# A change to a kernel

A Trainium2 kernel in Tile. Each change is traced through the code before it is run; then its result is given, and at the end why.

## The inputs

From the reference program:

~~~python
D_MODEL = 1024
BATCH = 1
SEQ = 256
DEPTH = 1
D_MIX = D_MODEL
RET_HEADS = 4
RET_DK = 128
RET_DV = 128
RET_CHUNK = 128
NSA_HEADS = 8
NSA_KV_GROUPS = 2
NSA_HPG = NSA_HEADS // NSA_KV_GROUPS
NSA_DH = 64
CMP_LEN = 32
CMP_STRIDE = 16
CMP_HID = 256
SEL_BLOCK = 64
SEL_TOPN = 16
WINDOW = 512
Q_BLOCK = 128
FORCED_SCORE = 1e9
ROPE_THETA = 10000.0
PEER_HEADS = 8
PEER_NKEYS = 128
PEER_EXPERTS = PEER_NKEYS * PEER_NKEYS
PEER_TOPK = 16
PEER_DQ = 256
PEER_DHALF = PEER_DQ // 2
PEER_TOK_BLOCK = 128
NORM_EPS = 1e-6
KV_COLS = NSA_KV_GROUPS * NSA_DH
IN_SPLITS = (RET_HEADS * RET_DK, RET_HEADS * RET_DK, RET_HEADS * RET_DV, RET_HEADS * RET_DV,
             NSA_HEADS * NSA_DH, KV_COLS, KV_COLS, KV_COLS, KV_COLS, KV_COLS, KV_COLS,
             NSA_HEADS * 3)
IN_COLS = sum(IN_SPLITS)
kernel_name = "hymba_retention_nsa_peer_block"
_drawn_inputs = setup_inputs
def setup_inputs(seed: int = 0) -> dict:
    key = jax.random.key(seed)
    ks = jax.random.split(key, 24)
    L = DEPTH
    def nrm(k, shape, s):
        return jax.random.normal(k, shape, jnp.float32) * s
    return {
        "x": nrm(ks[0], (BATCH, SEQ, D_MODEL), 1.0),
        "c": nrm(ks[1], (BATCH, D_MODEL), 1.0),
        "w_ada": nrm(ks[2], (L, D_MODEL, 6 * D_MODEL), 0.5 * D_MODEL ** -0.5),
        "b_ada": nrm(ks[3], (L, 6 * D_MODEL), 0.02),
        "g_norm_mix": 1.0 + nrm(ks[4], (L, D_MODEL), 0.02),
        "w_in": nrm(ks[5], (L, D_MODEL, IN_COLS), D_MODEL ** -0.5),
        "pe_cmp_k": nrm(ks[6], (L, CMP_LEN, NSA_DH), 0.1),
        "pe_cmp_v": nrm(ks[7], (L, CMP_LEN, NSA_DH), 0.1),
        "w_cmp_k1": nrm(ks[8], (L, CMP_LEN * NSA_DH, CMP_HID), (CMP_LEN * NSA_DH) ** -0.5),
        "b_cmp_k1": nrm(ks[9], (L, CMP_HID), 0.02),
        "w_cmp_k2": nrm(ks[10], (L, CMP_HID, NSA_DH), CMP_HID ** -0.5),
        "w_cmp_v1": nrm(ks[11], (L, CMP_LEN * NSA_DH, CMP_HID), (CMP_LEN * NSA_DH) ** -0.5),
        "b_cmp_v1": nrm(ks[12], (L, CMP_HID), 0.02),
        "w_cmp_v2": nrm(ks[13], (L, CMP_HID, NSA_DH), CMP_HID ** -0.5),
        "w_out": nrm(ks[14], (L, D_MIX, D_MODEL), D_MIX ** -0.5),
        "g_norm_ffn": 1.0 + nrm(ks[15], (L, D_MODEL), 0.02),
        "w_peer_q": nrm(ks[16], (L, D_MODEL, PEER_HEADS * PEER_DQ), D_MODEL ** -0.5),
        "peer_subkeys": nrm(ks[17], (L, PEER_HEADS, 2, PEER_NKEYS, PEER_DHALF), PEER_DHALF ** -0.5),
        "peer_down": nrm(ks[18], (L, PEER_EXPERTS, D_MODEL), D_MODEL ** -0.5),
        "peer_up": nrm(ks[19], (L, PEER_EXPERTS, D_MODEL), PEER_HEADS ** -0.5),
        "g_norm_final": 1.0 + nrm(ks[20], (D_MODEL,), 0.02),
    }
def setup_inputs(seed=0):
    import zlib
    import numpy as np
    out = dict(_drawn_inputs(seed))
    spreads = {}
    factors = {'b_ada': 3.115,
     'g_norm_mix': 7.646,
     'pe_cmp_k': 8.0,
     'pe_cmp_v': 7.506,
     'w_cmp_k1': 3.452,
     'b_cmp_k1': 8.0,
     'w_cmp_k2': 3.434,
     'b_cmp_v1': 40.92,
     'g_norm_ffn': 6.632,
     'g_norm_final': 8.257}
    for name, (base, spread) in spreads.items():
        noise = np.random.default_rng([zlib.crc32(name.encode()), seed]).standard_normal(out[name].shape)
        drawn = base * np.exp(spread * noise) if base else spread * noise
        out[name] = __import__('jax').numpy.asarray(drawn.astype(out[name].dtype))
    for name, factor in factors.items():
        out[name] = (out[name] * factor).astype(out[name].dtype)
    return out
~~~

## The kernel

This version passes the check below. Parts that the changes do not touch are left out, as marked.

~~~python
import math
from contextlib import ExitStack
import numpy as np
import concourse.bass as bass
import concourse.tile as tile
from concourse import mybir
from concourse.masks import make_identity
import concourse._compat as _compat
def _warn_once_fixed(msg, *args, **kwargs):
    pass
_compat.warn_once_per_call_stack = _warn_once_fixed
_compat.log.warn_once_per_call_stack = _warn_once_fixed
try:
    bass.log.warn_once_per_call_stack = _warn_once_fixed
except Exception:
    pass
F32 = mybir.dt.float32
F32R = mybir.dt.float32r
BF = mybir.dt.bfloat16
F16 = mybir.dt.float16
I32 = mybir.dt.int32
U32 = mybir.dt.uint32
AF = mybir.ActivationFunctionType
ALU = mybir.AluOpType
AX = mybir.AxisListType
PSUM = bass.MemoryType.PSUM
DRAM = bass.MemoryType.DRAM
P = 128
T = 256
D = 1024
KC = D // P
EPS = 1e-6
NEG = -1e30
TINY = float(np.finfo(np.float32).tiny)
NT = 128
WSC = 32768.0
RAW = 3
HB = 4
LB = 4
PRAW = 3
CQ = 1.7
CD = 1.15
GATE = 28
EARLY = 5
NF1 = 3
NF2 = 1
FAFTER = False
SPL = 1
CT = 1.1
AFTER = ("top",)
NCAND = 50
CAND = [(0, 0, 1, 16), (16, 1, 2, 8), (24, 2, 3, 5), (29, 3, 4, 4), (33, 4, 5, 3), (36, 5, 8, 2), (42, 8, 16, 1)]
def build(tc, I, out, dbg=None, stop=None):
    nc = tc.nc
    dbg = dbg or {}
    es = ExitStack()
    order = {"on": set()}
    class Ordered:
        def __init__(self, eng, name):
            self.eng, self.name = eng, name
        def __getattr__(self, name):
            fn = getattr(self.eng, name)
            def call(*a, **kw):
                i = fn(*a, **kw)
                if self.name in order["on"]:
                    tc.stamp_issue_order_token(i.ins, "start")
                return i
            return call
    V, S, G, PE = Ordered(nc.vector, "V"), Ordered(nc.scalar, "S"), nc.gpsimd, Ordered(nc.tensor, "PE")
    Q = Ordered(nc.sync, "Q")
    uid = [0]
    def mk(pool, shape, dt, tag, bufs=None):
        uid[0] += 1
        kw = {} if bufs is None else {"bufs": bufs}
        return pool.tile(list(shape), dt, tag=tag, name=f"{tag}_{uid[0]}", **kw)
    def dump(name, ap):
        if name in dbg:
            nc.gpsimd.dma_start(dbg[name], ap)
    def f(t):
        return t.bitcast(F32)
    pers = es.enter_context(tc.tile_pool(name="pers", bufs=1))
    stream = es.enter_context(tc.tile_pool(name="stream", bufs=3))
    psp = {}
    NB = {"S": 2, "T": 2, "C": 2, "O": 2, "acc": 4, "dn": 2, "w": 2}
    def psum_pool(name):
        if "es" in psp:
            psp["es"].close()
        psp["es"] = ExitStack()
        psp["p"] = psp["es"].enter_context(tc.tile_pool(name=name, bufs=1, space=PSUM, reuse_waits="tile"))
    psum_pool("ps1")
    dpool = es.enter_context(tc.tile_pool(name="dpool", bufs=1, space=DRAM))
    def bank(tag):
        return mk(psp["p"], (P, 512), F32, tag, bufs=NB[tag])
    ident = mk(pers, (P, P), F32, "ident")
    make_identity(nc, ident)
    x2d = mk(dpool, (P, 2, D), F32, "x2d")
    ga2d = mk(dpool, (1, D), F32, "ga2d")
    csd = mk(dpool, (1, D), F32, "csd")
    raws, splits, last = {}, {}, {}
    def load(key, src, shape=(P, D)):
        tag, bufs = {"A": ("rawA", 2), "B": ("rawB", 2), "wk": ("praw", PRAW), "wv": ("praw", PRAW)}.get(key[0], ("raw", RAW))
        r = mk(stream, (P, D), F32, tag, bufs=bufs)
        n = int(np.prod(shape[1:]))
        v = r[:, :n]
        if len(shape) == 3:
            v = v.rearrange("p (a b) -> p a b", a=shape[1])
        last["load"] = Q.dma_start(v, src)
        raws[key] = (r, n)
    def split(key, n=None):
        r, n = raws.pop(key)
        h = mk(stream, (P, D), F32R, "H", bufs=HB)
        l = mk(stream, (P, D), F32R, "L", bufs=LB)
        S.activation(h[:, :n], r[:, :n], AF.Copy)
        last["L"] = V.tensor_tensor(l[:, :n], r[:, :n], f(h[:, :n]), op=ALU.subtract)
        splits[key] = (h, l)
    def mm(o, a, b, start, stop):
        PE.matmul(o, a, b, start=start, stop=stop)
    def mm3(o, aH, aL, bH, bL, start, stop):
        PE.matmul(o, aH, bH, start=start, stop=False)
        PE.matmul(o, aH, bL, start=False, stop=False)
        PE.matmul(o, aL, bH, start=False, stop=stop)
    def rstd_of(pool, ss, n, inv, tag):
        v = mk(pool, (P, n), F32, tag + "v")
        V.tensor_scalar(v, ss, inv, EPS, op0=ALU.mult, op1=ALU.add)
# ... lines 125 to 129 left out
        V.tensor_tensor(t, y, y, op=ALU.mult)
        V.tensor_tensor(t, t, v, op=ALU.mult)
        V.tensor_scalar(t, t, -0.5, 1.5, op0=ALU.mult, op1=ALU.add)
        V.tensor_tensor(y, y, t, op=ALU.mult)
# ... lines 134 to 141 left out
        S.activation(s, u, AF.Sqrt, scale=1.0 / D)
# ... lines 143 to 146 left out
        V.scalar_tensor_tensor(t, y, u, y, op0=ALU.mult, op1=ALU.mult)
# ... lines 148 to 150 left out
    pp = pre.enter_context(tc.tile_pool(name="pp", bufs=1))
    early = ExitStack()
    pe_ = early.enter_context(tc.tile_pool(name="pe", bufs=1))
    wk = early.enter_context(tc.tile_pool(name="wk", bufs=2))
# ... lines 155 to 158 left out
    def table(func, dep=None):
        t = mk(pers, (P, 1), F32, "tinyo", bufs=2)
        S.activation(t, tiny if dep is None else dep, func, scale=0.0)
# ... lines 162 to 169 left out
    for tt in range(2):
        Q.dma_start(xn[:, tt, :], I["x"][tt * P:(tt + 1) * P, :])
    adar = {}
    def load_ada(j):
        r = mk(pp, (P, D), F32, "adaraw", bufs=4)
        Q.dma_start(r, I["wadaT"][j])
        adar[j] = r
    load_ada(KC)
    load_ada(0)
    def row_bcast(dst, src, c0, tag="S", copy=lambda o, i: S.activation(o, i, AF.Copy)):
        for hf in range(2):
            b = bank(tag)
            for q in range(4):
                j = c0 + hf * 4 + q
                mm(b[:, q * P:(q + 1) * P], src[:, j:j + 1].to_broadcast([P, P]), ident, True, True)
            copy(dst[:, hf * 512:(hf + 1) * 512], b)
    cs = mk(pp, (P, D), F32, "cs")
    th = mk(pp, (P, KC), F32, "th")
    S.activation(th, ccol, AF.Tanh, scale=0.5)
    V.scalar_tensor_tensor(th, th, 1.0, ccol, op0=ALU.add, op1=ALU.mult)
# ... lines 190 to 195 left out
    acc = mk(pers, (P, 48), F32, "acc")
    mod = mk(pers, (P, 48), F32, "mod")
    mcol = mk(pp, (P, 2, KC), F32, "mcol")
    def ada(j):
        if j not in adar:
            load_ada(j)
        w = adar.pop(j)
        V.scalar_tensor_tensor(w, w, 0.5, cs, op0=ALU.mult, op1=ALU.mult, accum_out=acc[:, j:j + 1])
    def ada_mod(a, b):
        V.tensor_tensor(mod[:, a:b], acc[:, a:b], badaT[:, a:b], op=ALU.add)
    def ada_m(n, a, b):
        s0 = (1 if n == 0 else 4) * KC
        V.scalar_tensor_tensor(mcol[:, n, a:b], mod[:, s0 + a:s0 + b], 1.0, gcols[:, n, a:b], op0=ALU.add, op1=ALU.mult)
    rest = [2 * KC + k for k in range(KC)] + [4 * KC + k for k in range(KC)] + [3 * KC + k for k in range(KC)]
    def filler(n=1):
        for _ in range(n):
            if rest:
                with (tc.issue_after(last["L"].ins) if FAFTER else ExitStack()):
                    ada(rest.pop(0))
    ss = mk(pp, (P, 2), F32, "ss")
    xT = mk(pe_, (P, KC, T), F32, "xT")
    for tt in range(2):
# ... lines 218 to 228 left out
    V.tensor_tensor(t1, r1, r1, op=ALU.mult)
    V.scalar_tensor_tensor(t1, t1, -0.5, v1, op0=ALU.mult, op1=ALU.mult)
    V.scalar_tensor_tensor(r1, t1, 1.5, r1, op0=ALU.add, op1=ALU.mult)
    dg1 = []
    for tt in range(2):
# ... lines 234 to 237 left out
    def x_product(i):
        b = bank("OC"[i // 2]).rearrange("p (a b) -> p a b", a=2)
        for kk in range(2):
            k = 2 * i + kk
            for tt in range(2):
                mm(b[:, kk, tt * P:(tt + 1) * P], xn[:, tt, k * P:(k + 1) * P], dg1[tt], True, True)
        return b
    def x_copy(i, b):
        S.activation(xT[:, 2 * i:2 * i + 2, :], b, AF.Copy)
# ... lines 247 to 252 left out
    NCB = 792
    def load_k(k):
        for j in (KC + k, k):
            if j not in adar:
                load_ada(j)
        load(("A", k), I["win_A"][k])
        load(("B", k), I["win_B"][k], (P, NCB))
    def m_col(k):
        V.tensor_scalar(mcol[:, 0, k:k + 1], acc[:, KC + k:KC + k + 1], gcols[:, 0, k:k + 1], gb[:, k:k + 1],
                        op0=ALU.mult, op1=ALU.add)
    highs = {}
    def a_high(k):
        r, _ = raws.pop(("A", k))
        h = mk(stream, (P, D), F32R, "H", bufs=HB)
        S.activation(h, r, AF.Copy)
        highs[k] = (r, h)
# ... lines 269 to 300 left out
        V.tensor_tensor(aL, ra, f(aH), op=ALU.subtract)
        V.tensor_tensor(hL[:, k, :], hs, f(hH[:, k, :]), op=ALU.subtract)
        rb, _ = raws.pop(("B", k))
# ... lines 304 to 331 left out
    G.affine_select(negv, negv, pattern=[[0, 4], [-1, P]], compare_op=ALU.is_ge, fill=NEG, base=0,
                    channel_multiplier=1)
    G.tensor_copy(negm, negv)
    def rope(dst, src, tab, tt, nh, dh, v=0):
        ro = mk(wk, (P, 2, 512), F32, "sq", bufs=2)
        t1, t2 = ro[:, 0, :], ro[:, 1, :]
# ... lines 338 to 352 left out
    def c_split(c, i):
        if ("C", c, i) not in raws:
            load(("C", c, i), I["win_C"][c, i])
        split(("C", c, i))
    def half(c, post, nf=0):
        o = [bank("C"), bank("C")]
        for i in range(4):
# ... lines 360 to 370 left out
        return o
    def rope_r(src, tt):
        rn = mk(wk, (P, 512), F32, "rn", bufs=3)
        rope(rn, src, ropeR, tt, 4, 128)
        return rn
    def rope_rT(dst, rn, tt):
        b = bank("T")
        for q in range(4):
            PE.transpose(b[:, q * P:(q + 1) * P], rn[:, q * P:(q + 1) * P], ident)
        S.activation(dst[:, :, tt * P:(tt + 1) * P], b.rearrange("p (a b) -> p a b", a=4), AF.Copy)
    def kn_rope(tt):
        rope(kn[:, tt, :], pk[tt][:, :384], ropeN, tt, 6, 64)
        S.activation(vcn[:, tt, :], pk[tt][:, 384:], AF.Copy)
# ... lines 384 to 387 left out
    for tt in range(2):
# ... lines 389 to 434 left out
    for tt in range(2):
# ... lines 436 to 446 left out
    for tt in range(2):
# ... lines 448 to 456 left out
        for tt in range(2):
# ... lines 458 to 488 left out
        V.tensor_tensor(w, u, u, op=ALU.mult)
        V.tensor_scalar(w, w, 0.044715, 1.0, op0=ALU.mult, op1=ALU.add)
        V.tensor_tensor(w, w, u, op=ALU.mult)
        S.activation(w, w, AF.Tanh, scale=math.sqrt(2.0 / math.pi))
        V.tensor_scalar(w, w, 1.0, 0.5, op0=ALU.add, op1=ALU.mult)
        V.tensor_tensor(hid, w, u, op=ALU.mult)
# ... lines 495 to 522 left out
        bv = b[:, :P].rearrange("p (g h c) -> p g h c", g=2, h=4)
# ... lines 524 to 529 left out
        V.tensor_reduce(m, s, axis=AX.X, op=ALU.max)
# ... lines 531 to 533 left out
        V.tensor_reduce(m, s, axis=AX.X, op=ALU.add)
        V.tensor_scalar(m, m, TINY, None, op0=ALU.max)
# ... lines 536 to 548 left out
        heads = (0, 1)
        mx = mk(wk, (P, 4), F32, "a_mx", bufs=3)
        sm = mk(wk, (P, 4), F32, "a_sm", bufs=3)
        tq = slice(tt * P, (tt + 1) * P)
# ... lines 553 to 594 left out
    def attn_pv(tt, p, res, pcT, ob):
        n = 2 * (tt + 1)
        for i in range(n + 1):
            for g in range(2):
                o = ob[g * 64:(g + 1) * 64, p * P:(p + 1) * P]
                if i < n:
                    br, m = i // (tt + 1), i % (tt + 1)
                    mm(o, vs[:, m, br * P + g * 64:br * P + (g + 1) * 64], res[g][:, i, :], i == 0, False)
                else:
                    mm(o, vblk[:, p, g * 64:(g + 1) * 64], pcT[:, g, :], False, True)
    def to_mix(mH, mL, tt, b):
        bv = b.rearrange("p (a b) -> p a b", a=4)
        tq = slice(tt * P, (tt + 1) * P)
        a = S.activation(mH[:, :, tq], bv, AF.Copy)
        b = V.tensor_tensor(mL[:, :, tq], bv, f(mH[:, :, tq]), op=ALU.subtract)
        return a, b
    def nsa(tt):
        pcT = cmp_softmax(tt)
        ob = bank("O")
        for p in range(4):
            res = attn_unit(tt, p)
            attn_pv(tt, p, res, pcT, ob)
        to_mix(mixNH, mixNL, tt, ob)
    decay = mk(pe_, (P, 4, T), F32, "xT")
    Q.dma_start(decay, I["decay"])
    sT = mk(pe_, (P, 4, T), F32, "sT")
    sT1 = mk(pe_, (P, 4, P), F32, "sT1")
    for hd in range(4):
        b = bank("S")
        mm(b[:, :T], krT[:, hd, :P], qrT[:, hd, :], True, True)
        mm(b[:, T:T + P], krT[:, hd, P:], qrT[:, hd, P:], True, True)
        V.tensor_tensor(sT[:, hd, :], b[:, :T], decay[:, hd, :], op=ALU.mult)
        V.tensor_tensor(sT1[:, hd, :], b[:, T:T + P], decay[:, hd, :P], op=ALU.mult)
    nsa(0)
    nsa(1)
    rv = mk(pe_, (P, 2, 512), F32, "rv")
    prv = half(1, lambda i: None, NF1)
    for tt in range(2):
        S.activation(rv[:, tt, :], prv[tt], AF.Copy)
    yns = []
    for tt in range(2):
# ... lines 636 to 658 left out
    for tt in range(2):
        sg = mk(wk, (P, 512), F32, "sg", bufs=2)
        yn = yns[tt]
        S.activation(sg, prg[tt], AF.Tanh, scale=0.5)
        V.scalar_tensor_tensor(sg, sg, 1.0, prg[tt], op0=ALU.add, op1=ALU.mult)
        V.scalar_tensor_tensor(yn, yn, 0.5, sg, op0=ALU.mult, op1=ALU.mult)
# ... lines 665 to 671 left out
    wop = pre.enter_context(tc.tile_pool(name="wo", bufs=1, reuse_waits="tile"))
# ... lines 673 to 675 left out
        r, _ = raws.pop(("wout", k))
# ... lines 677 to 679 left out
        V.tensor_tensor(l, r, f(h), op=ALU.subtract)
# ... lines 681 to 693 left out
    for tt in range(2):
        tq = slice(tt * P, (tt + 1) * P)
# ... lines 696 to 714 left out
        V.tensor_scalar(dg, ident, y, t, op0=ALU.mult, op1=ALU.mult)
# ... lines 716 to 738 left out
    for i in range(3):
        load(("wq", i), I["wq"][i])
    pre.close()
    if stop == "prefix":
        Q.dma_start(out[0:P, :], f(h2H).rearrange("p a b -> p (a b)")[:, :D])
        psp["es"].close()
        es.close()
        return
    psum_pool("ps3")
    gt = es.enter_context(tc.tile_pool(name="gt", bufs=2, reuse_waits="tile"))
    vlo = es.enter_context(tc.tile_pool(name="vlo", bufs=1, reuse_waits="tile"))
    vls = mk(vlo, (P, (NT // 2 + 4) * T), F32, "VL")
    VL = vls[:, :NT // 2 * T].rearrange("p (a b) -> p a b", a=NT // 2)
    small = vls[:, NT // 2 * T:]
    late = ExitStack()
    tabs = late.enter_context(tc.tile_pool(name="tabs", bufs=1, side="right", reuse_waits="tile"))
    tks = ExitStack()
    tk = tks.enter_context(tc.tile_pool(name="tk", bufs=1, side="right", reuse_waits="tile"))
    WG = 4
    tab = small[:, :T].bitcast(F16).rearrange("p (a b) -> p a b", a=2)
    tabw = small[:, T:T + T // 2].bitcast(F16)
    tabl = small[:, 2 * T:3 * T]
    iow = small[:, 3 * T:4 * T].bitcast(F16).rearrange("p (a b) -> p a b", b=WG)
    subT = mk(tk, (P, 16, P), F32, "subT")
    ioi = mk(tk, (P, P, WG), I32, "ioi")
    with tc.issue_after(spill.ins):
        nc.gpsimd.dma_start(subT, I["subT"])
        G.iota(ioi, pattern=[[1, P], [0, WG]], base=0, channel_multiplier=0)
    V.tensor_copy(iow, ioi)
    ioj = mk(tk, (P, NCAND, 16), BF, "ioj")
    V.tensor_copy(ioj, ioi[:, :NCAND, 0:1].to_broadcast([P, NCAND, 16]))
    tv1 = [mk(tk, (P, 16, 16), F32, f"tv1_{t}") for t in range(2)]
    ti1 = [mk(tk, (P, 16, 16), U32, f"ti1_{t}") for t in range(2)]
    VH = []
    state = {"t0": 0, "na": 0}
    def vtile(n):
        return VL[:, n, :] if n < NT // 2 else VH[0][:, n - NT // 2, :]
    def q_unit(i):
        h, l = splits.pop(("wq", i))
        b = bank("acc")[:, :T]
        for k in range(KC):
            ks = slice(k * P, (k + 1) * P)
            mm3(b, h[:, ks], l[:, ks], h2H[:, k, :], h2L[:, k, :], k == 0, k == KC - 1)
        q = mk(tk, (P, T), F32, "qTi", bufs=2)
        S.activation(q, b, AF.Copy)
        return i, q
    def score_unit(i, q):
        b = bank("w")[:, :T].rearrange("p (a b) -> p a b", a=2)
        for tt in range(2):
            mm(b[:, tt, :], q[:, tt * P:(tt + 1) * P], subT[:, i, :], True, True)
        s = mk(tk, (P, 2, P), F32, "sco", bufs=8)
        S.activation(s, b, AF.Copy)
        return s
    def top16(src, vals, idx, n, tag):
        V.max(vals[:, 0:8], src)
        V.max_index(idx[:, 0:8], vals[:, 0:8], src)
        s2 = mk(tk, (P, n), F32, tag, bufs=2)
        V.match_replace(s2, vals[:, 0:8], src, -3.0e38)
        V.max(vals[:, 8:16], s2)
        V.max_index(idx[:, 8:16], vals[:, 8:16], s2)
    def top_gen(sc):
        for i in range(16):
            while i not in sc:
                yield None
            b = sc.pop(i)
            for tt in range(2):
                top16(b[:, tt, :], tv1[tt][:, i, :], ti1[tt][:, i, :], P, "s2")
                yield 1.1
        for tt in range(2):
            fi = mk(tk, (P, 8, 2, 16), F32, "fi", bufs=2)
            V.tensor_copy(fi, ti1[tt].rearrange("p (a b) c -> p a b c", b=2))
            V.tensor_scalar(fi[:, :, 0, :], fi[:, :, 0, :], 128.0, None, op0=ALU.mult)
            v4 = tv1[tt].rearrange("p (a b) c -> p a b c", b=2)
            cand = mk(tk, (P, 8, NCAND), F32, "cand", bufs=2)
            cidx = mk(tk, (P, 8, NCAND), F32, "cidx", bufs=2)
            for src, dst in ((v4, cand), (fi, cidx)):
                for o, a0, a1, nb in CAND:
                    n = (a1 - a0) * nb
                    V.tensor_tensor(dst[:, :, o:o + n].rearrange("p h (a b) -> p h a b", b=nb),
                                    src[:, :, 0, a0:a1, None].to_broadcast([P, 8, a1 - a0, nb]),
                                    src[:, :, 1, None, 0:nb].to_broadcast([P, 8, a1 - a0, nb]), op=ALU.add)
                yield 1.1
            tv = mk(tk, (P, 8, 16), F32, "tv", bufs=2)
            tp = mk(tk, (P, 8, 16), U32, "tp", bufs=2)
            tpf = mk(tk, (P, 8, 16), BF, "tpf", bufs=2)
            ev = mk(tk, (P, 8, 16), F32, "ev", bufs=2)
            pend = None
            for p in range(8):
                top16(cand[:, p, :], tv[:, p, :], tp[:, p, :], NCAND, "s3")
                V.tensor_copy(tpf[:, p, :], tp[:, p, :])
                oh = mk(tk, (P, NCAND, 16), BF, "oh", bufs=2)
                V.tensor_tensor(oh, ioj, tpf[:, p:p + 1, :].to_broadcast([P, NCAND, 16]), op=ALU.is_equal)
                oe = mk(tk, (P, NCAND, 16), F32, "oe", bufs=3)
                G.tensor_tensor(oe, oh, cidx[:, p, :, None].to_broadcast([P, NCAND, 16]), op=ALU.mult)
                if pend is not None:
                    V.tensor_reduce(ev[:, p - 1, :], pend.rearrange("p j k -> p k j"), axis=AX.X, op=ALU.add)
                pend = oe
                yield 2.1
            V.tensor_reduce(ev[:, 7, :], pend.rearrange("p j k -> p k j"), axis=AX.X, op=ALU.add)
            ex = mk(tk, (P, 8, 16), F32, "ex", bufs=2)
            V.tensor_tensor(ex, tv, tv[:, :, 0:1].to_broadcast([P, 8, 16]), op=ALU.subtract)
            S.activation(ex, ex, AF.Exp)
            sm = mk(tk, (P, 8), F32, "smx", bufs=2)
            V.tensor_reduce(sm, ex, axis=AX.X, op=ALU.add)
            V.reciprocal(sm, sm)
            V.tensor_tensor(ex, ex, sm[:, :, None].to_broadcast([P, 8, 16]), op=ALU.mult)
            ei = mk(tk, (P, P), I32, "ei", bufs=2)
            V.tensor_copy(ei, ev.rearrange("p a b -> p (a b)"))
            e1 = mk(tk, (P, 2, P), I32, "e1", bufs=2)
            V.tensor_scalar(e1[:, 0, :], ei, 7, None, op0=ALU.arith_shift_right)
            V.tensor_scalar(e1[:, 1, :], ei, 127, None, op0=ALU.bitwise_and)
            ef = mk(tk, (P, 2, P), F32, "ef", bufs=2)
            V.tensor_copy(ef, e1)
            yield 1.3
            b = bank("w")[:, :3 * P].rearrange("p (a b) -> p a b", a=3)
            PE.transpose(b[:, 0, :], ef[:, 0, :], ident)
            PE.transpose(b[:, 1, :], ef[:, 1, :], ident)
            PE.transpose(b[:, 2, :], ex.rearrange("p a b -> p (a b)"), ident)
            tq = slice(tt * P, (tt + 1) * P)
            S.activation(tab[:, :, tq], b[:, 0:2, :], AF.Copy)
            wt = mk(tk, (P, P), F32, "wt", bufs=2)
            S.activation(wt, b[:, 2, :], AF.Copy, scale=WSC)
            dump(f"e{tt}", ev)
            dump(f"w{tt}", ex)
            V.tensor_copy(tabw[:, tq], wt)
            V.tensor_tensor(tabl[:, tq], wt, tabw[:, tq], op=ALU.subtract)
            yield 1.0
    def w_gen(ohp):
        half = NT // 2
        for gi in range(T // 4):
            t0 = gi * 4
            oh = []
            for n in (1, 0):
                o = mk(ohp, (P, P, WG), F16, f"o{n}")
                V.tensor_tensor(o, iow, tab[:, n, None, t0:t0 + WG].to_broadcast([P, P, WG]), op=ALU.is_equal)
                oh.append(o)
            ow = [mk(ohp, (P, P, WG), F16, f"ow{n}") for n in range(2)]
            V.tensor_tensor(ow[0], oh[1], tabw[:, None, t0:t0 + WG].to_broadcast([P, P, WG]), op=ALU.mult)
            for t in range(WG):
                S.activation(ow[1][:, :, t], oh[1][:, :, t], AF.Copy, scale=tabl[:, t0 + t:t0 + t + 1])
            b = bank("w").rearrange("p (a b) -> p a b", a=4)
            for t in range(WG):
                for n in range(2):
                    mm(b[:, t, :], oh[0][:, :, t], ow[n][:, :, t], n == 0, n == 1)
            yield 1.0
            bv = b.rearrange("p t i -> p i t")
            na = state["na"]
            for i0, buf in ((0, VL), (half, VH[0])):
                a = min(max(na - i0, 0), half)
                o = buf[:, :, t0:t0 + 4]
                if a:
                    V.scalar_tensor_tensor(o[:, :a, :], bv[:, i0:i0 + a, :], 1.0 / WSC, o[:, :a, :], op0=ALU.mult,
                                           op1=ALU.mult)
                if a < half:
                    S.activation(o[:, a:, :], bv[:, i0 + a:i0 + half, :], AF.Copy, scale=1.0 / WSC)
            state["t0"] = t0 + 4
            yield 0.4
    def down_unit(n):
        h, l = splits.pop(("down", n))
        b = bank("dn" if phase == "up" or n % 3 == 2 else "acc")[:, :T]
        for k in range(KC):
            ks = slice(k * P, (k + 1) * P)
            mm3(b, h[:, ks], l[:, ks], h2H[:, k, :], h2L[:, k, :], k == 0, k == KC - 1)
        t0 = state["t0"]
        v = vtile(n)
        if t0 < T:
            S.activation(v[:, t0:], b[:, t0:], AF.Gelu_apprx_tanh)
        if t0:
            g = mk(gt, (P, T), F32, "g")
            S.activation(g[:, :t0], b[:, :t0], AF.Gelu_apprx_tanh)
            V.tensor_tensor(v[:, :t0], v[:, :t0], g[:, :t0], op=ALU.mult)
        state["na"] = n + 1
    acc_o = []
    tl = VL.rearrange("p a b -> p (a b)")
    def gate_unit(m):
        cs2 = tl[:, 0:D]
        sm = tl[:, 5 * D:6 * D]
        id2, cols2, ga, row = sm[:, :P], sm[:, P:P + 72], sm[:, 2 * P:2 * P + KC], sm[:KC, 3 * P:4 * P]
        if m == 0:
            Q.dma_start(cs2, csd.to_broadcast([P, D]))
            Q.dma_start(cols2, I["cols"])
            make_identity(nc, id2)
        elif m <= KC:
            j = 5 * KC + m - 1
            w = tl[:, (1 + m % 4) * D:(2 + m % 4) * D]
            Q.dma_start(w, I["wadaT"][j])
            V.scalar_tensor_tensor(w, w, 0.5, cs2, op0=ALU.mult, op1=ALU.mult, accum_out=ga[:, m - 1:m])
        elif m == KC + 1:
            V.tensor_tensor(ga, ga, cols2[:, 5 * KC:6 * KC], op=ALU.add)
            b = bank("w")
            PE.transpose(b[:KC, :P], ga, id2)
            S.activation(row, b[:KC, :P], AF.Copy)
            Q.dma_start(ga2d.rearrange("o (k p) -> (o k) p", k=KC), row)
    def up_units(js, ap):
        ops = []
        for j in js:
            h, l = splits.pop(("up", j))
            v = vtile(j)
            a1 = mk(ap, (P, T), F32R, "a1", bufs=3)
            a2 = mk(ap, (P, T), F32R, "a2", bufs=3)
            S.activation(a1, v, AF.Copy)
            V.tensor_tensor(a2, v, f(a1), op=ALU.subtract)
            ops.append((j, h, l, a1, a2))
        if len(js) > 1:
            table(AF.Sqrt, f(ops[-1][3])[:, 0:1])
        for tt in range(2):
            tq = slice(tt * P, (tt + 1) * P)
            for hf in range(2):
                parts = 2 if len(js) > 1 and tt and hf else 1
# ... lines 948 to 953 left out
    NDN = NT if not dbg.get("_nt") else dbg["_nt"]
    NUP = NDN
    units = [("wq", i) for i in range(16)]
    side = []
    issued_u = [3]
    splitted = [0]
    seq = list(units)
    dn = list(range(NDN))
    seq += [("down", n) for n in dn]
    upn = [0]
    PRE = 4
    def load_to(i):
        while issued_u[0] <= i and issued_u[0] < len(seq):
            u = seq[issued_u[0]]
            load(u, I[u[0]][u[1]])
            issued_u[0] += 1
    def split_to(i):
        while splitted[0] <= i and splitted[0] < len(seq):
            with ExitStack() as late_:
                if splitted[0] < EARLY:
                    for a in mixed:
                        late_.enter_context(tc.issue_after(a.ins))
                split(seq[splitted[0]])
            splitted[0] += 1
    gen = None
    sc = {}
    phase = "top"
    gen = top_gen(sc)
    ohs = ExitStack()
    i = 0
    credit = 0.0
    qs = []
    apool = None
    LAST = 3
    while i < len(seq):
# ... lines 989 to 1000 left out
        if u == "down":
            down_unit(n)
        elif u == "up":
            up_units([n], apool)
            if n >= GATE and n % 4 == 0:
                gate_unit((n - GATE) // 4)
        i += 1
        credit = min(credit + (CQ if u == "wq" else CT if phase == "top" else CD), 3.0)
        while gen is not None and credit > 0:
            try:
                with (tc.issue_after(last["L"].ins) if phase in AFTER else ExitStack()):
                    c = next(gen)
            except StopIteration:
                c = 0
                if phase == "top":
                    tks.close()
                    vhi = es.enter_context(tc.tile_pool(name="vhi", bufs=1, reuse_waits="tile"))
                    VH.append(mk(vhi, (P, NT // 2, T), F32, "VH"))
                    ohp = ohs.enter_context(tc.tile_pool(name="ohp", bufs=2, side="right", reuse_waits="tile"))
                    gen = w_gen(ohp)
                    phase = "w"
                else:
                    gen = None
                    phase = "up"
                    ohs.close()
                    late.close()
                    apool = es.enter_context(tc.tile_pool(name="ap", bufs=2, side="right", reuse_waits="tile"))
                    acc_o += [[bank("acc"), bank("acc")], [bank("acc"), bank("acc")]]
                    rest = seq[issued_u[0]:]
                    head = seq[:issued_u[0]]
                    new = []
                    j = 0
                    for m, uu in enumerate(rest):
                        new += [("up", j), uu]
                        j += 1
                    new += [("up", m) for m in range(j, NUP)]
                    seq = head + new
                    dump("V", VL)
            if c is None:
                break
            credit -= c
# ... lines 1042 to 1044 left out
    nc.gpsimd.dma_start(x2s, x2d)
    nc.gpsimd.dma_start(g2s, ga2d.to_broadcast([P, D]))
    nc.gpsimd.dma_start(gfs, I["gfin"].to_broadcast([P, D]))
    order["on"] = {"V", "S", "PE", "Q"}
    ys = [tl[:, (4 + tt) * D:(5 + tt) * D] for tt in range(2)]
    jk = tl[:, 6 * D:7 * D]
    ss3 = [mk(apool, (P, 3), F32, f"ss3{tt}") for tt in range(2)]
    def gated(tt, c0, c1):
        return acc_o[tt][c0 // 512][:, c0 % 512:c0 % 512 + c1 - c0], ys[tt][:, c0:c1], x2s[:, tt, c0:c1], g2s[:, c0:c1]
    def y_mult(*p):
        b, y, x2, g2 = gated(*p)
        V.tensor_tensor(y, b, g2, op=ALU.mult)
    def y_add(*p):
        b, y, x2, g2 = gated(*p)
        V.tensor_tensor(y, y, x2, op=ALU.add)
    def y_sq(i, tt, c0, c1):
        S.activation(jk[:, c0:c1], ys[tt][:, c0:c1], AF.Square, accum_out=ss3[tt][:, i:i + 1])
    def y_g(eng, tt, c0, c1):
        eng.tensor_tensor(ys[tt][:, c0:c1], ys[tt][:, c0:c1], gfs[:, c0:c1], op=ALU.mult)
    def put(hf, tt):
        (nc.scalar if hf and tt else nc.sync).dma_start(out[tt * P:(tt + 1) * P, hf * 512:(hf + 1) * 512],
                                           ys[tt][:, hf * 512:(hf + 1) * 512])
# ... lines 1067 to 1074 left out
    V.tensor_tensor(r0[0], r0[0], r0[1], op=ALU.mult)
# ... lines 1076 to 1096 left out
_NAMES = ["x", "wadaT", "cols", "win_A", "win_B", "win_C", "wout", "pekT", "wk1", "bk1T",
          "wk2", "pevT", "wv1", "bv1T", "wv2", "wq", "subT", "down", "up", "gfin", "ropeN", "ropeR", "decay", "cmask",
          "rep", "bmask"]
def kernel(**inputs):
# ... lines 1101 to 1105 left out
    for n in _NAMES:
        a = host[n]
        arrays[f"in_{n}_dram"] = a
        aps[n] = nc.dram_tensor(f"in_{n}_dram", a.shape, mybir.dt.from_np(a.dtype), kind="ExternalInput").ap()
    o = nc.dram_tensor("out_0_dram", (T, D), F32, kind="ExternalOutput").ap()
# ... lines 1111 to 1122 left out
    rq, rk, rv, rg, nq, kc, vc, ks, vs, kw, vw, gt = np.split(
        w, np.cumsum([512, 512, 512, 512, 512, 128, 128, 128, 128, 128, 128]), axis=1)
# ... lines 1125 to 1142 left out
    def rope_table(d):
        inv = np.float32(10000.0) ** (-np.arange(0, d, 2, dtype=np.float32) / np.float32(d))
        a = pos[:, None] * inv[None, :]
        c, s = np.cos(a), np.sin(a)
        t = np.stack([np.concatenate([c, c], 1), np.concatenate([-s, s], 1)], 1)
        return t.reshape(2, P, 2, d).transpose(1, 0, 2, 3).astype(np.float32)
# ... lines 1149 to 1169 left out
~~~

## The check

Each version is built for the chip and then run in the instruction-level simulator with its race detector on. The run must end, and the outputs must be finite and agree with the reference within bounds. A version can fail by a data race, a semaphore race, a deadlock, NaN or inf, wrong values, a read of memory that it has not written, or a refusal by the build. The simulator fills memory that was never written with NaN and refuses most reads of bytes that still belong to an earlier tile. Tile gives a tile its slot at its first write; tiles of one tag take their slots in the order in which the code first writes them, while other ready work may be reordered; a deadlock over slots is found when the kernel is built.

## Change 1, to the kernel above

~~~diff
--- before.py
+++ after.py
@@ -35,7 +35,7 @@
 NT = 128
 WSC = 32768.0
 RAW = 3
-HB = 4
+HB = 3
 LB = 4
 PRAW = 3
 CQ = 1.7
@@ -46,6 +46,10 @@
 NF2 = 1
 FAFTER = False
 SPL = 1
+STEP = 6.0 * 1.1
+START_UP = 112
+ZC = 2048
+NQ = 32
 CT = 1.1
 AFTER = ("top",)
 NCAND = 50
@@ -96,6 +100,9 @@
     x2d = mk(dpool, (P, 2, D), F32, "x2d")
     ga2d = mk(dpool, (1, D), F32, "ga2d")
     csd = mk(dpool, (1, D), F32, "csd")
+    wdt = mk(dpool, (NT * P, T), F32, "wd")
+    wd2 = wdt
+    wd = wdt.rearrange("a (b o) -> (a b) o", o=1)
     raws, splits, last = {}, {}, {}
     def load(key, src, shape=(P, D)):
         tag, bufs = {"A": ("rawA", 2), "B": ("rawB", 2), "wk": ("praw", PRAW), "wv": ("praw", PRAW)}.get(key[0], ("raw", RAW))
@@ -625,6 +632,11 @@
         mm(b[:, T:T + P], krT[:, hd, P:], qrT[:, hd, P:], True, True)
         V.tensor_tensor(sT[:, hd, :], b[:, :T], decay[:, hd, :], op=ALU.mult)
         V.tensor_tensor(sT1[:, hd, :], b[:, T:T + P], decay[:, hd, :P], op=ALU.mult)
+    zero = mk(pe_, (P, ZC), F32, "zero")
+    G.memset(zero, 0.0)
+    wz = wdt.rearrange("(p a) b -> p (a b)", p=P)
+    for i in range(NT * T // ZC):
+        G.dma_start(wz[:, i * ZC:(i + 1) * ZC], zero)
     nsa(0)
     nsa(1)
     rv = mk(pe_, (P, 2, 512), F32, "rv")
@@ -747,32 +759,25 @@
     psum_pool("ps3")
     gt = es.enter_context(tc.tile_pool(name="gt", bufs=2, reuse_waits="tile"))
     vlo = es.enter_context(tc.tile_pool(name="vlo", bufs=1, reuse_waits="tile"))
-    vls = mk(vlo, (P, (NT // 2 + 4) * T), F32, "VL")
-    VL = vls[:, :NT // 2 * T].rearrange("p (a b) -> p a b", a=NT // 2)
-    small = vls[:, NT // 2 * T:]
-    late = ExitStack()
-    tabs = late.enter_context(tc.tile_pool(name="tabs", bufs=1, side="right", reuse_waits="tile"))
+    VS = [mk(vlo, (P, NQ, T), F32, f"V{i}") for i in range(NT // NQ)]
+    VL = VS[0]
     tks = ExitStack()
     tk = tks.enter_context(tc.tile_pool(name="tk", bufs=1, side="right", reuse_waits="tile"))
-    WG = 4
-    tab = small[:, :T].bitcast(F16).rearrange("p (a b) -> p a b", a=2)
-    tabw = small[:, T:T + T // 2].bitcast(F16)
-    tabl = small[:, 2 * T:3 * T]
-    iow = small[:, 3 * T:4 * T].bitcast(F16).rearrange("p (a b) -> p a b", b=WG)
     subT = mk(tk, (P, 16, P), F32, "subT")
-    ioi = mk(tk, (P, P, WG), I32, "ioi")
+    ioi = mk(tk, (P, NCAND, 16), I32, "ioi")
+    tok = mk(tk, (P, 2), I32, "tok")
+    tokf = mk(tk, (P, 2), F32, "tokf")
     with tc.issue_after(spill.ins):
         nc.gpsimd.dma_start(subT, I["subT"])
-        G.iota(ioi, pattern=[[1, P], [0, WG]], base=0, channel_multiplier=0)
-    V.tensor_copy(iow, ioi)
+        G.iota(ioi, pattern=[[1, NCAND], [0, 16]], base=0, channel_multiplier=0)
+        G.iota(tok, pattern=[[P, 2]], base=0, channel_multiplier=1)
     ioj = mk(tk, (P, NCAND, 16), BF, "ioj")
-    V.tensor_copy(ioj, ioi[:, :NCAND, 0:1].to_broadcast([P, NCAND, 16]))
+    V.tensor_copy(ioj, ioi)
+    V.tensor_copy(tokf, tok)
     tv1 = [mk(tk, (P, 16, 16), F32, f"tv1_{t}") for t in range(2)]
     ti1 = [mk(tk, (P, 16, 16), U32, f"ti1_{t}") for t in range(2)]
-    VH = []
-    state = {"t0": 0, "na": 0}
     def vtile(n):
-        return VL[:, n, :] if n < NT // 2 else VH[0][:, n - NT // 2, :]
+        return VS[n // NQ][:, n % NQ, :]
     def q_unit(i):
         h, l = splits.pop(("wq", i))
         b = bank("acc")[:, :T]
@@ -804,110 +809,85 @@
             for tt in range(2):
                 top16(b[:, tt, :], tv1[tt][:, i, :], ti1[tt][:, i, :], P, "s2")
                 yield 1.1
-        for tt in range(2):
-            fi = mk(tk, (P, 8, 2, 16), F32, "fi", bufs=2)
-            V.tensor_copy(fi, ti1[tt].rearrange("p (a b) c -> p a b c", b=2))
-            V.tensor_scalar(fi[:, :, 0, :], fi[:, :, 0, :], 128.0, None, op0=ALU.mult)
-            v4 = tv1[tt].rearrange("p (a b) c -> p a b c", b=2)
-            cand = mk(tk, (P, 8, NCAND), F32, "cand", bufs=2)
-            cidx = mk(tk, (P, 8, NCAND), F32, "cidx", bufs=2)
-            for src, dst in ((v4, cand), (fi, cidx)):
-                for o, a0, a1, nb in CAND:
-                    n = (a1 - a0) * nb
-                    V.tensor_tensor(dst[:, :, o:o + n].rearrange("p h (a b) -> p h a b", b=nb),
-                                    src[:, :, 0, a0:a1, None].to_broadcast([P, 8, a1 - a0, nb]),
-                                    src[:, :, 1, None, 0:nb].to_broadcast([P, 8, a1 - a0, nb]), op=ALU.add)
-                yield 1.1
-            tv = mk(tk, (P, 8, 16), F32, "tv", bufs=2)
-            tp = mk(tk, (P, 8, 16), U32, "tp", bufs=2)
-            tpf = mk(tk, (P, 8, 16), BF, "tpf", bufs=2)
-            ev = mk(tk, (P, 8, 16), F32, "ev", bufs=2)
-            pend = None
-            for p in range(8):
-                top16(cand[:, p, :], tv[:, p, :], tp[:, p, :], NCAND, "s3")
-                V.tensor_copy(tpf[:, p, :], tp[:, p, :])
-                oh = mk(tk, (P, NCAND, 16), BF, "oh", bufs=2)
-                V.tensor_tensor(oh, ioj, tpf[:, p:p + 1, :].to_broadcast([P, NCAND, 16]), op=ALU.is_equal)
-                oe = mk(tk, (P, NCAND, 16), F32, "oe", bufs=3)
-                G.tensor_tensor(oe, oh, cidx[:, p, :, None].to_broadcast([P, NCAND, 16]), op=ALU.mult)
-                if pend is not None:
-                    V.tensor_reduce(ev[:, p - 1, :], pend.rearrange("p j k -> p k j"), axis=AX.X, op=ALU.add)
-                pend = oe
-                yield 2.1
-            V.tensor_reduce(ev[:, 7, :], pend.rearrange("p j k -> p k j"), axis=AX.X, op=ALU.add)
-            ex = mk(tk, (P, 8, 16), F32, "ex", bufs=2)
-            V.tensor_tensor(ex, tv, tv[:, :, 0:1].to_broadcast([P, 8, 16]), op=ALU.subtract)
-            S.activation(ex, ex, AF.Exp)
-            sm = mk(tk, (P, 8), F32, "smx", bufs=2)
-            V.tensor_reduce(sm, ex, axis=AX.X, op=ALU.add)
-            V.reciprocal(sm, sm)
-            V.tensor_tensor(ex, ex, sm[:, :, None].to_broadcast([P, 8, 16]), op=ALU.mult)
-            ei = mk(tk, (P, P), I32, "ei", bufs=2)
-            V.tensor_copy(ei, ev.rearrange("p a b -> p (a b)"))
-            e1 = mk(tk, (P, 2, P), I32, "e1", bufs=2)
-            V.tensor_scalar(e1[:, 0, :], ei, 7, None, op0=ALU.arith_shift_right)
-            V.tensor_scalar(e1[:, 1, :], ei, 127, None, op0=ALU.bitwise_and)
-            ef = mk(tk, (P, 2, P), F32, "ef", bufs=2)
-            V.tensor_copy(ef, e1)
-            yield 1.3
-            b = bank("w")[:, :3 * P].rearrange("p (a b) -> p a b", a=3)
-            PE.transpose(b[:, 0, :], ef[:, 0, :], ident)
-            PE.transpose(b[:, 1, :], ef[:, 1, :], ident)
-            PE.transpose(b[:, 2, :], ex.rearrange("p a b -> p (a b)"), ident)
-            tq = slice(tt * P, (tt + 1) * P)
-            S.activation(tab[:, :, tq], b[:, 0:2, :], AF.Copy)
-            wt = mk(tk, (P, P), F32, "wt", bufs=2)
-            S.activation(wt, b[:, 2, :], AF.Copy, scale=WSC)
-            dump(f"e{tt}", ev)
-            dump(f"w{tt}", ex)
-            V.tensor_copy(tabw[:, tq], wt)
-            V.tensor_tensor(tabl[:, tq], wt, tabw[:, tq], op=ALU.subtract)
-            yield 1.0
-    def w_gen(ohp):
-        half = NT // 2
-        for gi in range(T // 4):
-            t0 = gi * 4
-            oh = []
-            for n in (1, 0):
-                o = mk(ohp, (P, P, WG), F16, f"o{n}")
-                V.tensor_tensor(o, iow, tab[:, n, None, t0:t0 + WG].to_broadcast([P, P, WG]), op=ALU.is_equal)
-                oh.append(o)
-            ow = [mk(ohp, (P, P, WG), F16, f"ow{n}") for n in range(2)]
-            V.tensor_tensor(ow[0], oh[1], tabw[:, None, t0:t0 + WG].to_broadcast([P, P, WG]), op=ALU.mult)
-            for t in range(WG):
-                S.activation(ow[1][:, :, t], oh[1][:, :, t], AF.Copy, scale=tabl[:, t0 + t:t0 + t + 1])
-            b = bank("w").rearrange("p (a b) -> p a b", a=4)
-            for t in range(WG):
-                for n in range(2):
-                    mm(b[:, t, :], oh[0][:, :, t], ow[n][:, :, t], n == 0, n == 1)
-            yield 1.0
-            bv = b.rearrange("p t i -> p i t")
-            na = state["na"]
-            for i0, buf in ((0, VL), (half, VH[0])):
-                a = min(max(na - i0, 0), half)
-                o = buf[:, :, t0:t0 + 4]
-                if a:
-                    V.scalar_tensor_tensor(o[:, :a, :], bv[:, i0:i0 + a, :], 1.0 / WSC, o[:, :a, :], op0=ALU.mult,
-                                           op1=ALU.mult)
-                if a < half:
-                    S.activation(o[:, a:, :], bv[:, i0 + a:i0 + half, :], AF.Copy, scale=1.0 / WSC)
-            state["t0"] = t0 + 4
-            yield 0.4
+        tops = [candidates(tt) for tt in range(2)]
+        st = [next(g) for g in tops]
+        yield 2.2
+        for p in range(8):
+            next(tops[0])
+            yield 1.1
+        wts = [soft(st[0]), None]
+        pend = None
+        for n in range(17):
+            tt, p = n // 8, n % 8
+            new = pick(st[tt], p) if n < 16 else None
+            if n < 8:
+                next(tops[1])
+            if n == 7:
+                wts[1] = soft(st[1])
+            if pend is not None:
+                put_weights((n - 1) // 8, (n - 1) % 8, pend, wts[(n - 1) // 8])
+            pend = new
+            yield STEP
+    def candidates(tt):
+        fi = mk(tk, (P, 8, 2, 16), F32, "fi", bufs=2)
+        V.tensor_copy(fi, ti1[tt].rearrange("p (a b) c -> p a b c", b=2))
+        V.tensor_scalar(fi[:, :, 0, :], fi[:, :, 0, :], 128.0, None, op0=ALU.mult)
+        v4 = tv1[tt].rearrange("p (a b) c -> p a b c", b=2)
+        cand = mk(tk, (P, 8, NCAND), F32, "cand", bufs=2)
+        cidx = mk(tk, (P, 8, NCAND), F32, "cidx", bufs=2)
+        for src, dst in ((v4, cand), (fi, cidx)):
+            for o, a0, a1, nb in CAND:
+                n = (a1 - a0) * nb
+                V.tensor_tensor(dst[:, :, o:o + n].rearrange("p h (a b) -> p h a b", b=nb),
+                                src[:, :, 0, a0:a1, None].to_broadcast([P, 8, a1 - a0, nb]),
+                                src[:, :, 1, None, 0:nb].to_broadcast([P, 8, a1 - a0, nb]), op=ALU.add)
+        tv = mk(tk, (P, 8, 16), F32, "tv", bufs=2)
+        tp = mk(tk, (P, 8, 16), U32, "tp", bufs=2)
+        tpf = mk(tk, (P, 8, 16), BF, "tpf", bufs=2)
+        st = (cidx, tv, tpf)
+        yield st
+        for p in range(8):
+            top16(cand[:, p, :], tv[:, p, :], tp[:, p, :], NCAND, "s3")
+            V.tensor_copy(tpf[:, p, :], tp[:, p, :])
+            yield st
+    def soft(st):
+        tv = st[1]
+        ex = mk(tk, (P, 8, 16), F32, "ex", bufs=2)
+        V.tensor_tensor(ex, tv, tv[:, :, 0:1].to_broadcast([P, 8, 16]), op=ALU.subtract)
+        S.activation(ex, ex, AF.Exp)
+        sm = mk(tk, (P, 8), F32, "smx", bufs=2)
+        V.tensor_reduce(sm, ex, axis=AX.X, op=ALU.add)
+        V.reciprocal(sm, sm)
+        V.tensor_tensor(ex, ex, sm[:, :, None].to_broadcast([P, 8, 16]), op=ALU.mult)
+        return ex
+    def pick(st, p):
+        cidx, tv, tpf = st
+        oh = mk(tk, (P, NCAND, 16), BF, "oh", bufs=1)
+        V.tensor_tensor(oh, ioj, tpf[:, p:p + 1, :].to_broadcast([P, NCAND, 16]), op=ALU.is_equal)
+        oe = mk(tk, (P, NCAND, 16), F32, "oe", bufs=2)
+        G.tensor_tensor(oe, oh, cidx[:, p, :, None].to_broadcast([P, NCAND, 16]), op=ALU.mult)
+        return oe
+    heads_done = [[]]
+    def put_weights(tt, p, oe, ex):
+        ev = mk(tk, (P, 16), F32, "ev", bufs=2)
+        V.tensor_reduce(ev, oe.rearrange("p j k -> p k j"), axis=AX.X, op=ALU.add)
+        V.tensor_scalar(ev, ev, float(T), tokf[:, tt:tt + 1], op0=ALU.mult, op1=ALU.add)
+        ei = mk(tk, (P, 16), I32, "ei", bufs=3)
+        V.tensor_copy(ei, ev)
+        group = []
+        for k in range(16):
+            i = G.indirect_dma_start(wd, bass.IndirectOffsetOnAxis(ap=ei[:, k:k + 1], axis=0), ex[:, p, k:k + 1],
+                                     None, compute_op=ALU.add)
+            for o in group:
+                tc.declare_no_dep(i.ins, o.ins, reason="a head's places all differ")
+            group.append(i)
     def down_unit(n):
         h, l = splits.pop(("down", n))
         b = bank("dn" if phase == "up" or n % 3 == 2 else "acc")[:, :T]
         for k in range(KC):
             ks = slice(k * P, (k + 1) * P)
             mm3(b, h[:, ks], l[:, ks], h2H[:, k, :], h2L[:, k, :], k == 0, k == KC - 1)
-        t0 = state["t0"]
-        v = vtile(n)
-        if t0 < T:
-            S.activation(v[:, t0:], b[:, t0:], AF.Gelu_apprx_tanh)
-        if t0:
-            g = mk(gt, (P, T), F32, "g")
-            S.activation(g[:, :t0], b[:, :t0], AF.Gelu_apprx_tanh)
-            V.tensor_tensor(v[:, :t0], v[:, :t0], g[:, :t0], op=ALU.mult)
-        state["na"] = n + 1
+        S.activation(vtile(n), b, AF.Gelu_apprx_tanh)
     acc_o = []
     tl = VL.rearrange("p a b -> p (a b)")
     def gate_unit(m):
@@ -934,6 +914,7 @@
         for j in js:
             h, l = splits.pop(("up", j))
             v = vtile(j)
+            V.tensor_tensor(v, v, wts.pop(j), op=ALU.mult)
             a1 = mk(ap, (P, T), F32R, "a1", bufs=3)
             a2 = mk(ap, (P, T), F32R, "a2", bufs=3)
             S.activation(a1, v, AF.Copy)
@@ -966,6 +947,10 @@
         while issued_u[0] <= i and issued_u[0] < len(seq):
             u = seq[issued_u[0]]
             load(u, I[u[0]][u[1]])
+            if u[0] == "up":
+                w = mk(apool, (P, T), F32, "wt", bufs=4)
+                Q.dma_start(w, wd2[u[1] * P:(u[1] + 1) * P, :])
+                wts[u[1]] = w
             issued_u[0] += 1
     def split_to(i):
         while splitted[0] <= i and splitted[0] < len(seq):
@@ -975,6 +960,7 @@
                         late_.enter_context(tc.issue_after(a.ins))
                 split(seq[splitted[0]])
             splitted[0] += 1
+    wts = {}
     gen = None
     sc = {}
     phase = "top"
@@ -1005,6 +991,24 @@
             if n >= GATE and n % 4 == 0:
                 gate_unit((n - GATE) // 4)
         i += 1
+        if i == len(seq) - 2 and gen is not None:
+            for _ in gen:
+                pass
+            gen = None
+        if phase == "top" and gen is None and i >= 16 + START_UP:
+            phase = "up"
+            tks.close()
+            apool = es.enter_context(tc.tile_pool(name="ap", bufs=2, side="right", reuse_waits="tile"))
+            acc_o += [[bank("acc"), bank("acc")], [bank("acc"), bank("acc")]]
+            rest = seq[issued_u[0]:]
+            head = seq[:issued_u[0]]
+            new = []
+            j = 0
+            for m, uu in enumerate(rest):
+                new += [("up", j), uu]
+                j += 1
+            new += [("up", m) for m in range(j, NUP)]
+            seq = head + new
         credit = min(credit + (CQ if u == "wq" else CT if phase == "top" else CD), 3.0)
         while gen is not None and credit > 0:
             try:
@@ -1012,30 +1016,7 @@
                     c = next(gen)
             except StopIteration:
                 c = 0
-                if phase == "top":
-                    tks.close()
-                    vhi = es.enter_context(tc.tile_pool(name="vhi", bufs=1, reuse_waits="tile"))
-                    VH.append(mk(vhi, (P, NT // 2, T), F32, "VH"))
-                    ohp = ohs.enter_context(tc.tile_pool(name="ohp", bufs=2, side="right", reuse_waits="tile"))
-                    gen = w_gen(ohp)
-                    phase = "w"
-                else:
-                    gen = None
-                    phase = "up"
-                    ohs.close()
-                    late.close()
-                    apool = es.enter_context(tc.tile_pool(name="ap", bufs=2, side="right", reuse_waits="tile"))
-                    acc_o += [[bank("acc"), bank("acc")], [bank("acc"), bank("acc")]]
-                    rest = seq[issued_u[0]:]
-                    head = seq[:issued_u[0]]
-                    new = []
-                    j = 0
-                    for m, uu in enumerate(rest):
-                        new += [("up", j), uu]
-                        j += 1
-                    new += [("up", m) for m in range(j, NUP)]
-                    seq = head + new
-                    dump("V", VL)
+                gen = None
             if c is None:
                 break
             credit -= c
~~~

### Trace

1. The hunks in order.
- `HB` 4 to 3: one slot fewer for tag "H". New constants `STEP`, `START_UP`, `ZC`, `NQ`.
- New DRAM tile `wdt` (16384, 256) fp32, flat view `wd` of 4194304 rows.
- New SBUF tile `zero` (128, 2048) in `pe_`, GpSimd memset, GpSimd DMAs into `wdt`.
- `vls` and `VH` become four tiles `VS`, tags V0 to V3; `tab`, `tabw`, `tabl`, `iow` go; `ioi` reshaped; new `tok`, `tokf`.
- `top_gen` is split into `candidates`, `soft`, `pick`, `put_weights`; `w_gen` goes; 16 accumulating indirect DMAs per head with `declare_no_dep`.
- `down_unit` writes Gelu straight to `vtile(n)`.
- `up_units` multiplies by `wts.pop(j)`; `load_to` loads tag "wt" (4 slots) from `wd2`.
- The switch to phase "up" moves; `tks.close()` moves with it.

2. Zeroing. `wz` is 128 × 32768 elements; `NT * T // ZC` = 16 DMAs of 2048 columns cover all of it. The source is SBUF, the destination DRAM, both fp32. `G.memset(zero, 0.0)` writes the source first, and the tile history gives the read its wait. `zero` adds 8 KiB to the early phase, whose total cannot be formed from the printed lines.

3. SBUF in phase "top". Before the change this phase held `vls`, 68 × 256 × 4 = 68 KiB, beside `tk`; `VH` came only after `tks.close()`. Now all four `VS` tiles are written before the switch, which needs i ≥ 128, so 4 × 32 KiB = 128 KiB stands beside `tk`; `VH` came only after `tks.close()` before.
- `stream`, 4 KiB per slot: rawA 2, rawB 2, praw 3, raw 3, H 3, L 4 = 17 slots, 69632 bytes.
- `vlo`: 131072 bytes. `gt` has no printed tile left.
- `tk`: subT 8192, ioi 3200, tok and tokf 64, ioj 1600, tv1/ti1 4096, qTi 2048, sco 8192, s2 1024, s3 about 448, fi 2048, cand 3200, cidx 3200, tv/tp/tpf 2560, ex 1024, smx 64, oh 1600, oe 6400, ev 128, ei 192: 49280 bytes.
- Sum 249984 bytes, before `pers`, `h2H` and `h2L`.

4. Does that disagree with the passing code? The Trainium skill, page "SBUF — State Buffer", gives about 208 KiB usable, 212992 bytes. The same count on the old code, phase "up": stream 18 slots = 72 KiB, `vls` 68, `VH` 64, a1/a2 6, gt 2 = 212 KiB, plus `h2H` and `h2L`, read at (128, 8, 256) in four-byte type, 16 KiB: 228 KiB. That version passed, so 17 or 18 slots overstates `stream`. The tags are strings chosen in `load`, and the callers for "wk" and "wv" are left out; some tags may be unused or smaller. The count is redone as a bound.

5. The bound. Let X be `pers`, h2 and the real `stream` at HB = 4. Old peak: X + 68 + 64 + 8 (a1/a2, g) ≤ 208, so X ≤ 68 KiB; old phase "w" held `ohp` with four tags × 1 KiB × 2 = 8 KiB plus gt 2, so X ≤ 66 KiB. New peak: X − 4 + 128 + 48.1 = X + 172.1 KiB, which fits only when X ≤ 35.9 KiB. A lower bound for X from printed lines only: H 4 slots 16 KiB, L 16 KiB, raw 12 KiB, rawA 8, rawB 8 (both loaded in `load_k`) give 60 KiB; h2H and h2L 16 KiB give 76 KiB. That exceeds the 66 just derived, so whole-pool reservation at 208 KiB does not describe the passing build. Slots are taken at first write, so dead tags may free bytes. With rawA and rawB treated as free: H, L, raw, h2 = 60 KiB, inside 66, which agrees with the passing code.

6. The new peak on that lenient count. H 12288, L 16384, raw 12288, h2 32768/2 = 16384, `ident` 512: 57856 bytes. With `VS` 131072: 188928. That leaves about 23,900 bytes under about 208 KiB, and 40448 under the full 224 KiB. `tk` asks 49280. Against the physical 229376 bytes the total 238208 is over by 8832.

7. Can first-write allocation ease it? V3 is first written at n = 96, i = 112, while `tk` closes at i ≥ 128 and gen finished. The generator costs 35.2 + 2.2 + 8.8 + 17 × 6.6 = 158.4 credit; income is at most 16 × 1.7, then 1.1 per unit, so it ends near i = 135 to 142, where `i == len(seq) - 2` drains it. V3 is therefore written with `tk` open. By then subT, sco, qTi, ioi and s2 (22656 bytes) are dead. Only reuse of one tag's bytes by another open pool would bring 238208 down to 215552, still about 2,700 above about 208 KiB, though below 229376. The pools are laid left and `side="right"`, with slots sized per tag. The sum fails on every count against 208 KiB.

8. The scatter index. `ev` = expert id, at most 16383; times 256 plus `tokf` = 128·tt + partition, at most 4194303, below 2^24 and inside `wd`. Row e = 128·i0 + i1 is read back as `wd2[j*P:(j+1)*P]`, tile j, partition i1, as `vtile(j)` is laid out. Within one DMA the token differs per partition, so indices are unique. Within a head the 16 experts differ, which justifies `declare_no_dep` by element. The Trainium skill, page "DMA: Bandwidth & Descriptors", warns that an accumulate beside another access of the same bytes loses writes; that across heads the edges are kept, since `group` is reset on each call, is assumed here, not traced. Whether the detector tracks DRAM finer than the whole indirect destination, the Trainium skill does not say; a race report stays possible.

9. Slots in the generator. `oe` has 2 slots: pick n, then `put_weights` of n − 1 frees the older. `ex`, `cand`, `cidx`, `tv`, `tpf` have two tiles for two slots. At n = 7 `next(tops[1])` finishes head 7 before `soft(st[1])`; each generator has 9 yields and gets 9 calls. n = 16 only flushes head 7 of tt = 1.

10. Later places. `tl` is V0, 8192 floats; `jk` ends at 7 × 1024. `gate_unit(0)` runs at n = 28 and writes columns 0 to 1024 (tiles 0 to 3) and 5120 onward up to 5632 (tiles 20, 21), all consumed. `splits` lookahead against HB = 3 and the four "wt" slots, with `LAST = 3`, depends on lines 989 to 1000, which are left out; a slot deadlock cannot be excluded.

11. Weighing. The SBUF total in phase "top" grows by 60 KiB for `VS` with `tk` still open, and steps 6 and 7 put it above the usable space. That is met at build, before any run. Below it rank a slot deadlock from `HB = 3` and a race on the scatter. The forecast is a refusal for lack of space, with doubt from the mismatch in steps 4 and 5.

Verdict before the run: the build refuses it (chance of passing: 14 in 100).

### Result

The version failed with a data race.

~~~text
RaceCondition: Single-core race (core 0)
READ(wd_5_74) without proper synchronization with prior op WRITE(wd_5_74) that updates DMASW5_49 to 528, but this READ only waited on DMASW5_49 >= 512. Both are SDMA packets (numbered per (queue, engine) ring, over the whole run, in the order their producers registered them): prior is packet #261 on SWDGE queue 0 (qPoolDynamic) engine 13; current is packets on HWDGE queue of SP (qSPDynamicHW) engines 0,1,2,3,4,5,6,7,8,9,10,11,12,13,14,15 (#234 on engine 0): different DMA queues, and nothing but a waited semaphore orders packets across queues. Remedy: wait the earlier DMA's semaphore before iss [cut]
Prior Instruction I-7482 :  PL DMACopy wait:S[DMASW2_49]>=528 out=[dt.float32@wd_5_74_set:[[1, 4194304], [1, 1]]] in=[dt.float32@ex_911_5231_set+112:[[128, 128], [1, 1]], dt.int32@ei_1164_7478_set:[[16, 128], [1, 1]], R[Pool_last_index_7480]] queue=qPoolDynamic mode=Copy oob_is_err=True cce_op=AluOpType.add single_packet=False ant_dge_precooked=False  update:S[DMASW5_49]+=16
Current Instruction I-7763 :  SP DMACopy wait:S[DMASW4_49]>=528 out=[dt.float32@wt_1198_7762_set:[[256, 128], [1, 256]]] in=[dt.float32@wd_5_74_set:[[256, 128], [1, 256]]] queue=qSPDynamicHW mode=Copy oob_is_err=True cce_op=AluOpType.bypass single_packet=False ant_dge_precooked=True  update:S[DMAHW2_49]+=16
Prior Instruction Traceback:
  File
~~~

## Trying a fix

The SP load of `wt_1198` from `wd2` (I-7763) is not ordered after a Pool accumulate into `wd` (I-7482). That accumulate raises `DMASW5_49` to 528, while the load is known only to have waited for 512. The source offset 112 is 7 * 16 + 0, so I-7482 is `p` = 7, `k` = 0, the first of sixteen scatters. The remedy text and traceback are cut. `tc.declare_no_dep` removes the ordering inside each group, so completion of one scatter no longer implies completion of the earlier ones. Likely the dependency history still lets later full-range scatters supersede earlier ones, leaving the load without an edge to this one. Distinct places justify unordered adds, but not an early read. A repair must order the load after all sixteen. Removing the only printed `declare_no_dep` restores that chain for every head; waiting at the load could instead use a manual edge from each scatter.

~~~diff
--- before.py
+++ after.py
@@ -875,11 +875,7 @@
         ei = mk(tk, (P, 16), I32, "ei", bufs=3)
         V.tensor_copy(ei, ev)
-        group = []
         for k in range(16):
-            i = G.indirect_dma_start(wd, bass.IndirectOffsetOnAxis(ap=ei[:, k:k + 1], axis=0), ex[:, p, k:k + 1],
-                                     None, compute_op=ALU.add)
-            for o in group:
-                tc.declare_no_dep(i.ins, o.ins, reason="a head's places all differ")
-            group.append(i)
+            G.indirect_dma_start(wd, bass.IndirectOffsetOnAxis(ap=ei[:, k:k + 1], axis=0), ex[:, p, k:k + 1],
+                                 None, compute_op=ALU.add)
     def down_unit(n):
         h, l = splits.pop(("down", n))
~~~

Each scatter names the whole of `wd`, so without the declaration it waits for its predecessor, and the load waits for the last and thereby for all 256. No tile or byte is added, and the chain follows Pool's existing order, so a new slot deadlock is unlikely. The remaining doubts are the dependency history for indirect accumulates and faults hidden behind the first report, in the reuse of `tk` space by `apool` or in the left-out tail. Chance of passing: 77 in 100.

The patched version passed the check.

The pass confirms that the removed declaration was the fault and that no second fault hid behind it in this check; the patched version was not run on a chip. It does not show how Tile lost the edge, which the try marks as likely. The patch cures the race but orders more than needed: a head's sixteen adds go to different places, and it gives up their overlap. No other printed place needs the same mending.

## Why change 1 failed

The Trainium skill, page "DMA: Bandwidth & Descriptors", states the rule that decides: a DMA that reads what another DMA wrote must wait on that DMA's completion semaphore. Before the change, the weights reached `VL` and `VH` through PSUM and never crossed DRAM, so no such pair of DMAs existed for them.

A chip is exposed as well, since nothing but a waited semaphore orders these two queues and the load lacks that wait, so it can miss a weight; not run.

The trace in hindsight. No step asked what orders the load of "wt" after the scatters. Step 8 cited `wd2[j*P:(j+1)*P]` for layout only, and accepted `declare_no_dep` because "the 16 experts differ". That covers writer against writer; 16 unlinked writers and a reader on the SP queue were printed and called for a count of the reader's waits. "Across heads the edges are kept, since `group` is reset" was assumed; the patched version has no `group`, and its adds across heads are ordered by the same chain as those within a head.

Steps 6, 7 and 11 were wrong: the sums recount (49280, 238208), but the kernel built with its four `VS` tiles and `tk` open. Steps 4 and 5 had already found the same counting at odds with passing code, and step 6 rested on a guessed allocation model. The limit of 35.9 KiB in step 5 came from the same kind of count; the build went through although that step's own lenient count is 60 KiB. How the total fits is not shown by the printed lines. The slot deadlock of step 10 did not occur, since the build would have found it. Step 10 also gave `gate_unit(0)` too wide a range: `id2` and `cols2` end at column 5320, inside tile 20; this did not bear on the result.

To carry over. When `declare_no_dep` unlinks several writes to one tile, list every later access to the bytes that they may write and find what orders it after each unlinked write, directly or through another wait. A space count that fails on the passing version should not decide the forecast.
